# A change to a kernel

A Trainium2 kernel in raw Bass. Each change is traced through the code before it is run; then its result is given, and at the end why.

## The inputs

From the reference program:

~~~python
D_MODEL = 2048
BATCH = 1
SEQ = 512
DEPTH = 2
ROPE_THETA = 10000.0
ROPE_DIM = 64
Q_BLOCK = 128
NORM_EPS = 1e-6
NEG_INF = -1e30
DA_HEADS = 4
DA_QK_DIM = 64
DA_V_DIM = 128
DA_WIDTH = DA_HEADS * DA_V_DIM
DA_SUBLN_EPS = 1e-5
SW_HEADS = 16
SW_KV_HEADS = 2
SW_HEAD_DIM = 64
SW_WINDOW = 128
SW_WIDTH = SW_HEADS * SW_HEAD_DIM
SW_KV_WIDTH = SW_KV_HEADS * SW_HEAD_DIM
MLA_HEADS = 4
MLA_NOPE_DIM = 128
MLA_ROPE_DIM = 64
MLA_V_DIM = 128
MLA_Q_RANK = 512
MLA_KV_RANK = 512
MLA_WIDTH = MLA_HEADS * MLA_V_DIM
D_MIX = DA_WIDTH + SW_WIDTH + MLA_WIDTH
IN_SPLITS = (
    2 * DA_HEADS * DA_QK_DIM, 2 * DA_HEADS * DA_QK_DIM, DA_WIDTH, DA_WIDTH,
    SW_WIDTH, SW_KV_WIDTH, SW_KV_WIDTH, SW_WIDTH,
    MLA_Q_RANK, MLA_KV_RANK, MLA_ROPE_DIM, MLA_WIDTH,
)
D_IN = 5952
DEPTH_2 = 1
D_MIX_2 = D_MODEL
POOL_WIDTH = D_MIX_2 // 2
SSM_WIDTH = D_MIX_2 - POOL_WIDTH
POOL_WINDOWS = (2, 4, 8, 16)
N_POOL_GROUPS = len(POOL_WINDOWS)
POOL_GROUP = POOL_WIDTH // N_POOL_GROUPS
def setup_inputs(seed=0):
    out = dict(first_inputs(seed))
    for name, value in second_inputs(seed + 1).items():
        if name != "x":
            out[name + "_2"] = value
    return out
def setup_inputs(seed=0):
    import zlib
    import numpy as np
    out = dict(_drawn_inputs(seed))
    spreads = {}
    factors = {'diff_subln_w': 2.817,
     'sink_logits': 4.522,
     'mla_q_norm_w': 8.0,
     'mla_kv_norm_w': 8.0,
     'norm_gain_2': 8.0,
     'pool_scale_2': 23.295,
     'a_re_2': 64.0,
     'a_im_2': 62.968,
     'log_dt_2': 64.0,
     'b_re_2': 64.0,
     'b_im_2': 64.0,
     'c_re_2': 64.0,
     'c_im_2': 64.0,
     'final_gain_2': 7.711,
     'p_2': 8.0,
     'w_ple_2': 8.0,
     'w_ple_gate_2': 8.0}
    for name, (base, spread) in spreads.items():
        noise = np.random.default_rng([zlib.crc32(name.encode()), seed]).standard_normal(out[name].shape)
        drawn = base * np.exp(spread * noise) if base else spread * noise
        out[name] = __import__('jax').numpy.asarray(drawn.astype(out[name].dtype))
    for name, factor in factors.items():
        out[name] = (out[name] * factor).astype(out[name].dtype)
    return out
~~~

## The kernel

This version passes the check below. Parts that the changes do not touch are left out, as marked.

~~~python
from contextlib import ExitStack
import numpy as np
import concourse.bass as bass
from concourse import mybir
F32 = mybir.dt.float32
F32R = mybir.dt.float32r
BF16 = mybir.dt.bfloat16
I32 = mybir.dt.int32
ALU = mybir.AluOpType
ACT = mybir.ActivationFunctionType
AX = mybir.AxisListType.X
P = 128
T = 512
TT = T // P
D = 2048
KT = D // P
# ... lines 17 to 33 left out
PARAM_LAYOUT = [("pre", 32), ("post", 32), ("sub", 2), ("qn", 8), ("kvn", 8), ("gain2", 16), ("pscale", 8),
                ("dskip", 8), ("fgain", 16), ("sink", 32), ("lam4", 8)]
PARAM_COLS = sum(w for _, w in PARAM_LAYOUT)
POLE_COLS, SSM_COLS = 96, 3072
def feature_major(x):
    return np.asarray(x)[0].T.reshape(KT, P, T).transpose(1, 0, 2)
# ... lines 40 to 118 left out
        self.eng, self.sem, self.n, self.i, self.per = eng, sem, 0, None, 0
    def link(self, ins):
        ins.then_inc(self.sem, 1)
        self.n += 1
        self.eng.wait_ge(self.sem, self.n if self.i is None else self.i * self.per + self.n)
# ... lines 124 to 134 left out
def build_program(nc, x, positions, w_in, w_uq, w_ukv, w_out, p_2, w_in_2, w_pool_2, w_glu_2, w_out_2, w_ple_2,
                  w_ple_gate_2, params, ssm_params, consts, out):
    at, UNITS, ROUNDS = plan_units()
    with ExitStack() as ctx:
        def sb(name, shape, dt=F32):
            return ctx.enter_context(nc.sbuf_tensor(name, shape, dt))
        def sem(name):
            return ctx.enter_context(nc.semaphore(name))
        act_hi = sb("act_hi", [P, KT, T], F32R)
        act_lo = sb("act_lo", [P, KT, T], F32R)
        tiles = sb("tiles", [P, KT, T])
# ... lines 146 to 153 left out
        rstd = sb("rstd", [P, T])
# ... lines 155 to 174 left out
        wide = att[:, 0:8192].rearrange("p (k n) -> p k n", k=KT)
        last_sqs = [rstd[:], sq[:, 1]]
# ... lines 177 to 181 left out
        def C(name, i=0, n=None):
            o, w = c_at[name]
            return col[:, o + i:o + i + (n or 1)]
# ... lines 185 to 215 left out
        gemm_ps = ctx.enter_context(nc.psum_tensor("gemm_ps", [P, 2, T], F32))
        s_ps = ctx.enter_context(nc.psum_tensor("s_ps", [P, 2, T], F32))
        to_ps = ctx.enter_context(nc.psum_tensor("to_ps", [P, 4, T], F32))
        t_ps, o_ps = to_ps[:, 0:2], to_ps[:, 2:4]
        a_scores = [s_ps[:, :, :], to_ps[:, 1:3]]
        x_dram = nc.dram_tensor("x_scratch", [P, KT, T], F32).ap()
        gate_dram = nc.dram_tensor("gate_scratch", [P, KT, T], F32).ap()
        raw_in = [sem(f"raw_in{i}") for i in range(RING)]
        whi_done = sem("whi_done")
        wlo_done = sem("wlo_done")
        mm_done = sem("mm_done")
        bank_taken = [sem("bank0_taken"), sem("bank1_taken")]
        par_in = sem("par_in")
        x_in = [sem(f"x_in{c}") for c in range(4)]
        cst_in = sem("cst_in")
        ready = sem("ready")
        dve_own, act_own = sem("dve_own"), sem("act_own")
        hi_done, act_ready = sem("hi_done"), sem("act_ready")
        sq_done = sem("sq_done")
        ssq_in, ssq_out, sqrt_done, rstd_done = (sem(k) for k in ("ssq_in", "ssq_out", "sqrt_done", "rstd_done"))
        eps_set, last_sq = sem("eps_set"), sem("last_sq")
        rcol_tp, rcol_done = sem("rcol_tp"), sem("rcol_done")
        lat_in, lat_hi, lat_ready = sem("lat_in"), sem("lat_hi"), sem("lat_ready")
        rope_mm, roped = sem("rope_mm"), sem("roped")
        rot_in = [sem(f"rot_in{b}") for b in range(4)]
        gate_tanh, gate_done, gate_out = sem("gate_tanh"), sem("gate_done"), sem("gate_out")
        gates_in, x_back, x_out = sem("gates_in"), sem("x_back"), sem("x_out")
        xnew = sem("xnew")
        scores, shifted, maxed, exped, normed = (sem(k) for k in ("scores", "shifted", "maxed", "exped", "normed"))
        p_tp, p_copied, pv_done, o_taken = (sem(k) for k in ("p_tp", "p_copied", "pv_done", "o_taken"))
        kv_dup = sem("kv_dup")
        kv_taken, v_tp, v_in = sem("kv_taken"), sem("v_tp"), sem("v_in")
        ple_taken = sem("ple_taken")
        trig_in, trig_out = sem("trig_in"), sem("trig_out")
        lam_sum, lam_mm, lam_exp = sem("lam_sum"), sem("lam_mm"), sem("lam_exp")
        sub_sq, sub_mm, sub_var, sub_sqrt = sem("sub_sq"), sem("sub_mm"), sem("sub_var"), sem("sub_sqrt")
        y_ready, sq_sum = sem("y_ready"), sem("sq_sum")
        poles_in, ssm_in, ssm_tp, ssm_tpc = sem("poles_in"), sem("ssm_in"), sem("ssm_tp"), sem("ssm_tpc")
        ssm_exp, ssm_e0 = sem("ssm_exp"), sem("ssm_e0")
        turns_done, ang_done, trig_done, bu_done, bu_read = (sem(k) for k in (
            "turns_done", "ang_done", "trig_done", "bu_done", "bu_read"))
        state_done, ssm_y = sem("state_done"), sem("ssm_y")
        gelu_y, gelu_sq, gelu_in, gelu_tanh, gelu_done = (sem(k) for k in (
            "gelu_y", "gelu_sq", "gelu_in", "gelu_tanh", "gelu_done"))
        g_ready, gates_back, gates_scaled = sem("g_ready"), sem("gates_back"), sem("gates_scaled")
        pool_ready, pool_hi, pool_split = sem("pool_ready"), sem("pool_hi"), sem("pool_split")
# ... lines 262 to 267 stand in the diff
        for l in range(LAYERS):
            order += [f"cq{l}", f"ckv{l}", f"post{l}", f"x{l + 1}"]
        order += ["fin"]
        NORMS = {k: i for i, k in enumerate(order)}
        VERS, total = {}, 0
        for k, n_tiles in [("x0", 16), ("y0", 16), ("x1", 16), ("y1", 16), ("x2", 16), ("g", 8), ("y2", 16), ("h", 16)]:
            VERS[k] = total
            total += n_tiles
        SSQ = {"x0": 1, "cq0": 2, "ckv0": 3, "post0": 4, "x1": 5, "cq1": 6, "ckv1": 7, "post1": 8, "x2": 9, "fin": 10}
        def unit_end(key, units):
            return 2 * RING + 2 * (at[key][0] + units)
        ATT_ITEMS = 48
        FIRST = {"C": 0, "A": 16, "B": 32}
        SCALE = {"A": 64 ** -0.5, "B": 64 ** -0.5, "C": 192 ** -0.5}
        def item(l, br, m):
            return l * ATT_ITEMS + FIRST[br] + m, m // 4, m % 4
        LAST = 16 + 4
        HALF_AT = {br: {h + h // 6 if br != "B" else h: h for h in range(16)} for br in "CAB"}
        GATES_AT = {br: {9: 0, 18: 1} if br != "B" else {8: 0, 16: 1} for br in "CAB"}
        ROPES = {"C": 0, "A": 3, "B": 11}
        ROPE_N = 20
        ROPE_A = (0, 4, 1, 5, 2, 6, 3, 7)
        K_ROPE = (8, 11)
        B_SWAPPED = 7
        gate_rounds, gate_tile = [], []
        GATE_ROUNDS, SPILLED = 8, 4
        Y_ORDER = (12, 13, 14, 15, 0, 1, 2, 3, 4, 5, 6, 7, 8, 9, 10, 11)
        Y_UNITS = (3, 0, 1, 2)
        GROUPS = (1, 2, 3, 0)
        GATE_TURN = (8, 9, 10, 11, 12, 13, 14, 15, 0, 1, 2, 3, 4, 5, 6, 7)
        POOL_LAST = (2, 3, 0, 1)
        for l in range(LAYERS):
            for key, t0 in (("bg1", 8), ("bg0", 4), ("cg", 12), ("ag", 0)):
                for r in range(2):
                    gate_rounds.append(at[(key, l)][1] + r)
                    gate_tile.append(t0 + 2 * r)
        N_PAR = 2
        block = ctx.enter_context(nc.Block())
        @block.sync
        def _(sp):
            def slot_free(u):
                sp.wait_ge(wlo_done, u + 1)
            def load(u, slot, dst, src, inc=32):
                sp.dma_start(dst, src).then_inc(raw_in[slot], inc)
            def two_pairs(key, w, col0):
                u0 = at[key][0]
# ... lines 314 to 317 left out
            def wide_cols(key, w, col0, pairs, after=0):
                u0 = at[key][0] + 4 * after
                with sp.Fori(0, pairs) as i:
# ... lines 321 to 323 left out
            def rotate(l, br, views, first=0):
                for k, (t, sems) in enumerate(views, first):
                    n = l * ROPE_N + ROPES[br] + k
                    for s, v in sems:
                        sp.wait_ge(s, v)
                    if n >= 4:
                        sp.wait_ge(roped, n - 3)
                    for p in range(0, P, 32):
                        sp.dma_start(rot[n % 4][p:p + 32], t[p ^ 32:(p ^ 32) + 32]).then_inc(rot_in[n % 4], 16)
            for l in range(LAYERS):
# ... lines 334 to 356 left out
                if l:
                    sp.wait_ge(ssq_out, SSQ[f"x{l}"])
                rotate(l, "C", [(tiles[:, 9], [(bank_taken[0], at[("uq", l)][1] + 4)]),
                                (tiles[:, 10], [(bank_taken[1], at[("uq", l)][1] + 4)]),
                                (tiles[:, 8], [(bank_taken[1], at[("ckr", l)][1] + 2)])])
# ... lines 362 to 375 left out
                for n in range(8):
                    slot_free(u0 + n)
                    load(None, n % 4, wide_slot(w_raw, n % 4), w[:, 2 * n:2 * n + 2, A_V:A_V + 512])
                    if n in (4, 7):
                        sp.wait_ge(p_tp, l * ATT_ITEMS + 16)
# ... lines 381 to 395 left out
                for n in range(32):
                    slot_free(at[("wo", l)][0] + n)
                    k, c = Y_UNITS[n % 4] * UK, n // 4 * UC
                    load(None, n % 4, w_raw[:, n % 4], wo[:, k:k + UK, c:c + UC])
            w2 = w_in_2[0].rearrange("(k p) f -> p k f", p=P)
            two_pairs(("si", 0), w2, 2048)
            wide_cols(("si", 0), w2, 2048 + 2 * UC, 2, after=2)
            wide_cols(("sg", 0), w2, 3072, 4)
            wide_cols(("pg", 0), w2, 1024, 4)
            wide_cols(("pi", 0), w2, GROUPS[0] * UC, 3)
            wide_cols(("pi", 0), w2, GROUPS[3] * UC, 1, after=3)
            wg = w_glu_2[0].rearrange("(k p) f -> p k f", p=P)
            u0 = at[("glu", 0)][0]
            def wp_load(r):
                u = u0 + wp_unit(r)
                slot_free(u)
                load(None, u % RING, w_raw[:, u % RING, 0:2], w_pool_2[0, GROUPS[r]].rearrange("(k p) f -> p k f", p=P))
            def glu_load(r):
                for j in range(2):
                    u = u0 + glu_unit(r, j)
                    slot_free(u)
                    for half in range(2):
                        c = r * 128 + 1024 - half * 1024
                        load(None, u % RING, w_raw[:, u % RING, :, half * 128:half * 128 + 128],
                             wg[:, j * UK:(j + 1) * UK, c:c + 128], 16)
            wp_load(0)
            wp_load(1)
            glu_load(0)
            wp_load(2)
            glu_load(1)
            wp_load(3)
            for r in range(2, 8):
                glu_load(r)
            wo2 = w_out_2[0].rearrange("(k p) f -> p k f", p=P)
            wp = w_ple_2[0].rearrange("(k p) f -> p k f", p=P)
            u0 = at[("wo2", 0)][0]
            def ple_load(r):
                u = u0 + ple_unit(r)
                slot_free(u)
                load(None, u % RING, w_raw[:, u % RING, 0:2], wp[:, :, r * 256:r * 256 + 256])
            for i in range(8):
                for j in range(4):
                    u = u0 + wo2_unit(i, j)
                    slot_free(u)
                    load(None, u % RING, w_raw[:, u % RING], wo2[:, j * UK:(j + 1) * UK, i * UC:(i + 1) * UC])
                if i:
# ... lines 442 to 451 stand in the diff
        def _(pool):
            pool.nop().then_inc(wlo_done, RING)
            with pool.Fori(0, UNITS // RING) as i:
                for s in range(RING):
                    for half in range(2):
                        k = slice(2 * half, 2 * half + 2)
# ... lines 458 to 463 stand in the diff
            split_to = [0]
            def split_one(u, slot, turn):
                act.wait_ge(raw_in[slot], turn * 32 + 32)
                act.wait_ge(mm_done, u * 2 + 2)
                for k in range(0, UK, 2):
                    act.copy(w_hi[:, slot, k:k + 2], w_raw[:, slot, k:k + 2]).then_inc(whi_done, 1)
            def split_until(u):
                a, b = split_to[0], min(u, UNITS)
                while a < b and (a % RING or b - a < 2 * RING):
                    split_one(a, a % RING, a // RING)
                    a += 1
                if b > a:
                    n = (b - a) // RING
                    with act.Fori(0, n) as i:
                        for s in range(RING):
                            split_one(i * RING + (a + s), s, i + a // RING)
                    a += n * RING
                    while a < b:
                        split_one(a, a % RING, a // RING)
                        a += 1
                split_to[0] = max(split_to[0], b)
            def through(key, units):
                split_until(at[key][0] + units + RING)
            def root(norm):
                i, to = NORMS[norm], rstd_lat if norm[0] == "c" else rstd[:]
                act.wait_ge(eps_set, 1)
                act.activation(C("warm", i), C("eps"), ACT.Sqrt)
                act.wait_ge(ssq_out, i + 1)
                act.activation(to, o_ps[:, 0, :], ACT.Sqrt, bias=C("eps"),
                               scale=1.0 / (512 if norm[0] == "c" else D)).then_inc(sqrt_done, 1)
            def split_act(version, kt, src, scale):
                act.activation(act_hi[:, kt], src, ACT.Copy, scale=scale).then_inc(hi_done, 1)
            def gate_step(n, f):
                act.wait_ge(bank_taken[f], gate_rounds[n] + 2)
                if n:
                    act.wait_ge(gate_done, 2 * n)
                act.activation(tanh_g[:, f], gate[:, f], ACT.Tanh, scale=0.5).then_inc(gate_tanh, 1)
            def gate_store(n):
                act.wait_ge(gate_done, 2 * n + 2)
                act.dma_start(gate_dram[:, gate_tile[n]:gate_tile[n] + 2, :], gate[:, :, :]).then_inc(gate_out, 16)
            def exp_step(l, br, m):
                n, h, qb = item(l, br, m)
                b = n % 2
                sm = small[:, 32 * b:32 * b + 32]
                act.wait_ge(maxed, n + 1)
                if br != "B" and n >= 3:
                    act.wait_ge(p_tp, n - 2)
                if br == "B":
                    w0 = 0 if qb else 128
                    for j in range(4):
                        v = prob[n % 3][:, j * 256 + w0:(j + 1) * 256]
                        act.activation(v, v, ACT.Exp, bias=sm[:, 4 + j:5 + j], scale=SCALE[br],
                                       accum_out=sm[:, 8 + j:9 + j])
                    act.activation(sm[:, 12:16], sm[:, 16:20], ACT.Exp).then_inc(exped, 1)
                else:
                    nk = (qb + 1) * 128
                    for c in range(2 if br == "A" else 1):
                        src = s_ps[:, n % 2, 0:nk] if br == "C" else a_scores[n % 2][:, c, 0:nk]
                        last = act.activation(prob[n % 3][:, c * 512:c * 512 + nk], src, ACT.Exp,
                                              bias=sm[:, 4 + c:5 + c], scale=SCALE[br],
                                              accum_out=sm[:, 8 + c:9 + c])
                    last.then_inc(exped, 1)
            def pt_step(l, br, m):
# ... lines 527 to 531 left out
                if br == "B":
                    v = t_ps[:, :, :].rearrange("p a (s k q) -> p (a s) k q", s=2, k=2)
                    o = prob_t[:, b, :].rearrange("p (a k q) -> p a k q", a=4, k=2)
                    if qb:
                        act.copy(prob_t[:, b, :], t_ps[:, :, :].rearrange("p a n -> p (a n)")).then_inc(p_copied, 1)
                    else:
                        act.copy(o[:, :, 1], v[:, :, 1]).then_inc(p_copied, 1)
                else:
                    nk = (qb + 1) * 128
                    act.copy(prob_t[:, b, 0:nk], t_ps[:, 0, 0:nk]).then_inc(p_copied, 1)
            def split_y(l, i):
                kt = Y_ORDER[i]
                act.wait_ge(y_ready, KT * l + (4 if i < 4 else max(8, i + 1)))
                act.wait_ge(mm_done, unit_end(("ag", l), 8))
                act.activation(act_hi[:, kt], tiles[:, kt], ACT.Copy, scale=0.5).then_inc(hi_done, 1)
# ... lines 547 to 572 left out
            def split_x0(c):
# ... lines 574 to 576 left out
                for kt in range(4 * c, 4 * c + 4):
                    act.activation(act_hi[:, kt], tiles[:, kt], ACT.Copy, scale=C("pre", kt)).then_inc(hi_done, 1)
# ... lines 579 to 597 left out
            for l in range(LAYERS):
                through(("ckv", l), 4)
                root(f"cq{l}")
                for kt in range(4):
# ... lines 602 to 604 left out
                    act.copy(sub_hi[:, kt], tiles[:, 12 + kt]).then_inc(lat_hi, 1)
                through(("uq", l), 4)
                if l == 0:
# ... lines 608 to 611 left out
                    act.activation(C("elam", 0, 4), o_ps[:, 1, 0:4], ACT.Exp).then_inc(lam_exp, 1)
                through(("bg1", l), 2)
                root(f"ckv{l}")
                for kt in range(4):
                    act.wait_ge(lat_in, 8 * l + 4 + kt + 1)
                    act.wait_ge(mm_done, unit_end(("uq", l), 4))
                    act.copy(sub_hi[:, kt], tiles[:, kt]).then_inc(lat_hi, 1)
# ... lines 619 to 639 left out
                for i in range(4, KT):
                    split_y(l, i)
                act.wait_ge(y_ready, KT * (l + 1))
# ... lines 643 to 645 left out
                if l == LAYERS - 1:
# ... lines 647 to 654 left out
                    act.activation(half_sin, ang, ACT.Sin, scale=0.5)
# ... lines 656 to 663 left out
                for kt in range(KT):
                    act.wait_ge(xnew, KT * l + kt + 1)
                    act.wait_ge(mm_done, unit_end(("wo", l), 32))
                    act.activation(act_hi[:, kt], tiles[:, kt], ACT.Copy,
                                   scale=C("pre", 16 + kt) if l == 0 else C("gain2", kt)).then_inc(hi_done, 1)
# ... lines 669 to 679 left out
            def turns(n):
# ... lines 681 to 685 left out
                for h in range(2):
                    mark = own.mark(act.activation(s[:, h * CHUNKS:(h + 1) * CHUNKS], chunk_no, ACT.Identity,
                                                   bias=C("magic", 0), scale=scol[:, 1, 2 * n + h:2 * n + h + 1]))
                own.wait(mark)
                act.activation(s, s, ACT.Identity, bias=C("magic", 1)).then_inc(turns_done, 1)
            def trig(n):
# ... lines 692 to 694 left out
                act.activation(s, s, ACT.Sin, scale=TWO_PI_SAFE)
                act.activation(c, c, ACT.Sin, bias=C("half_pi"), scale=-TWO_PI_SAFE).then_inc(trig_done, 1)
            def gelu_square(k):
                act.wait_ge(gelu_y, k + 1)
                own.link(act.activation(o_ps[:, k % 2], tiles[:, 8 + k], ACT.Square))
                act.activation(o_ps[:, k % 2], o_ps[:, k % 2], ACT.Identity, bias=C("gelu_1"),
                               scale=0.044715).then_inc(gelu_sq, 1)
            def gelu(k):
                act.wait_ge(gelu_in, k + 1)
                act.activation(o_ps[:, k % 2], o_ps[:, k % 2], ACT.Tanh, scale=0.7978845608028654).then_inc(gelu_tanh, 1)
            def gates_out(r):
# ... lines 706 to 708 left out
                for f in range(2):
                    act.wait_ge(mm_done, unit_end(("sg", 0), 4 * r + 3) + f + 1)
                    act.copy(gate_raw[:, f], gemm_ps[:, f, :]).then_inc(bank_taken[f], 1)
# ... lines 712 to 745 left out
            act.dma_start(att[:, 0:8192].rearrange("p (k n) -> p k n", k=KT), gate_dram[:, :, :]).then_inc(gates_back, 16)
            def gate_tanh_step(nth):
# ... lines 748 to 752 left out
                act.activation(tanh_s[nth % 2][:], src, ACT.Tanh, scale=0.5).then_inc(gate_tanh, 1)
            def pool_split_hi(r):
                for k in range(2):
# ... lines 756 to 758 left out
                    act.copy(sub_hi[:, 2 * (r % 2) + k], tiles[:, 2 * GROUPS[r] + k]).then_inc(pool_hi, 1)
# ... lines 760 to 775 left out
            for k in range(8):
                act.activation(act_hi[:, k], tiles[:, 8 + k], ACT.Copy, scale=0.5).then_inc(hi_done, 1)
# ... lines 778 to 785 left out
            def split_y2(kt):
                if kt == 0:
                    act.wait_ge(y_ready, 2 * KT + 1)
                if kt == 8:
                    act.wait_ge(y_ready, 2 * KT + 2)
                    act.wait_ge(mm_done, unit_end(("glu", 0), 20))
                act.activation(act_hi[:, (kt + 8) % 16], tiles[:, kt], ACT.Copy,
                               scale=0.5 if kt < 8 else 0.25).then_inc(hi_done, 1)
            for r in range(8):
# ... lines 795 to 798 left out
                    act.wait_ge(bank_taken[1], at[("glu", 0)][1] + r + 1)
                else:
                    act.wait_ge(pool_ready, 8)
                act.activation(tanh2, gemm_ps[:, 0, :], ACT.Tanh, scale=0.5).then_inc(bank_taken[0], 1)
                if r < 4:
                    gate_tanh_step(8 + 2 * r)
                    gate_tanh_step(9 + 2 * r)
                through(("glu", 0), last + 1)
                if r >= 4:
                    split_y2(2 * r - 8)
                    split_y2(2 * r - 7)
            for kt in range(8, KT):
                split_y2(kt)
            act.dma_start(wide, x_dram[:, :, :]).then_inc(x_back, 16)
            act.dma_start(att[:, 8192:9216].rearrange("p (t d) -> p t d", t=4),
                          p_2[0, 0].rearrange("(t p) d -> p t d", p=P)).then_inc(p_in, 16)
            through(("wo2", 0), 4)
            for k in range(2):
                act.wait_ge(pt_tp, 1)
                act.copy(sub_hi[:, k], t_ps[:, k, :]).then_inc(pt_hi, 1)
            through(("wo2", 0), 38)
            act.wait_ge(mm_done, unit_end(("wo2", 0), 38))
            for kt in range(KT):
                act.wait_ge(bank_taken[kt % 2], at[("wo2", 0)][1] + kt // 2 + 2)
                act.copy(act_hi[:, kt], tiles[:, kt]).then_inc(hi_done, 1)
                if kt in (5, 9):
                    through(("wo2", 0), 39 + kt // 8)
            act.wait_ge(p_in, 16)
            act.wait_ge(pt_tp, 1)
            split_until(at[("pleg", 0)][0] + RING)
            with act.Fori(0, 7) as i:
                u0, r0 = at[("pleg", 0)]
                for s in range(RING - 1):
                    split_one(i * RING + (u0 + RING + s), s, i + (u0 + RING) // RING)
                for f in range(2):
                    if f:
                        split_one(i * RING + (u0 + 2 * RING - 1), RING - 1, i + (u0 + RING) // RING)
                    act.wait_ge(mm_done, i * 8 + (unit_end(("pleg", 0), 3) + f + 1))
                    act.wait_ge(pleg_tanh, i * 2 + (f + 1))
                    act.activation(sq[:, f], gemm_ps[:, f, :], ACT.Tanh, scale=0.5).then_inc(bank_taken[f], 1)
            for f in range(2):
                act.wait_ge(mm_done, unit_end(("pleg", 0), 31) + f + 1)
                act.wait_ge(pleg_tanh, 14 + f + 1)
                act.activation(sq[:, f], gemm_ps[:, f, :], ACT.Tanh, scale=0.5).then_inc(bank_taken[f], 1)
            for f in range(2):
                act.wait_ge(fin_in, f + 1)
# ... lines 845 to 850 stand in the diff
            tt, ts, stt = dve.tensor_tensor, dve.tensor_scalar, dve.scalar_tensor_tensor
            def round_done(key, last_unit, f):
                dve.wait_ge(mm_done, last_unit * 2 + (2 * RING + 2 * at[key][0] + f + 1))
            def take(f, dst, scale=rstd, ps=gemm_ps):
                if scale is None:
                    dve.tensor_copy(dst, gemm_ps[:, f, :]).then_inc(bank_taken[f], 1)
                else:
                    tt(dst, ps[:, f, :], scale[:], ALU.mult).then_inc(bank_taken[f], 1)
            def lo_part(version, kt, scale, place=None):
                dve.wait_ge(hi_done, VERS[version] + (kt if place is None else place) + 1)
                if scale is None:
                    ins = tt(act_lo[:, kt], tiles[:, kt], act_hi[:, kt].bitcast(F32), ALU.subtract)
                else:
                    ins = stt(act_lo[:, kt], tiles[:, kt], scale, act_hi[:, kt].bitcast(F32), ALU.mult, ALU.subtract)
                ins.then_inc(act_ready, 1)
            def square_sum(first):
                for kt in range(4):
                    t = tiles[:, first + kt]
                    if kt == 0:
                        own.link(tt(sq[:, 0], t, t, ALU.mult))
                    else:
                        own.link(tt(sq[:, 1], t, t, ALU.mult))
                        ins = tt(sq[:, 0], sq[:, 0], sq[:, 1], ALU.add)
                        if kt < 3:
                            own.link(ins)
                        else:
                            ins.then_inc(ssq_in, 1)
            def rms(norm):
                to = rstd_lat if norm[0] == "c" else rstd[:]
                dve.wait_ge(sqrt_done, NORMS[norm] + 1)
                dve.reciprocal(to, to).then_inc(rstd_done, 1)
                dve.wait_ge(rstd_done, NORMS[norm] + 1)
            def latent(l, which, first, gain):
                n0 = 8 * l + 4 * which
                for kt in range(5):
                    if kt < 4:
                        stt(tiles[:, first + kt], tiles[:, first + kt], C(gain, 4 * l + kt), rstd_lat,
                            ALU.mult, ALU.mult).then_inc(lat_in, 1)
                    if kt:
                        dve.wait_ge(lat_hi, n0 + kt)
                        tt(sub_lo[:, kt - 1], tiles[:, first + kt - 1], sub_hi[:, kt - 1].bitcast(F32),
                           ALU.subtract).then_inc(lat_ready, 1)
            def gate_take(n, key, r):
                for f in range(2):
                    round_done(key, 4 * r + 3, f)
# ... lines 896 to 898 left out
                    used = n // GATE_ROUNDS * KT + 2 * max(0, n % GATE_ROUNDS - SPILLED)
# ... lines 900 to 902 left out
            def gate_end(n):
                for f in range(2):
                    dve.wait_ge(gate_tanh, 2 * n + f + 1)
                    stt(gate[:, f], tanh_g[:, f], 1.0, gate[:, f], ALU.add, ALU.mult).then_inc(gate_done, 1)
# ... lines 907 to 930 left out
            def max_step(l, br, m):
# ... lines 932 to 937 left out
                if br == "B":
# ... lines 939 to 948 left out
                    own.link(stt(v(4), v(0), -SCALE[br], neg_sink, ALU.mult, ALU.min))
# ... lines 950 to 955 left out
            def norm_step(l, br, m):
# ... lines 957 to 962 left out
                if br == "B":
# ... lines 964 to 966 left out
                    own.link(dve.reciprocal(sm[:, 20:24], sm[:, 8:12]))
                    tt(p, p, sm[:, 20:24].unsqueeze(2).broadcast_to([P, 4, 256 - w0]), ALU.mult).then_inc(normed, 1)
                elif br == "A":
                    own.link(dve.reciprocal(sm[:, 20:22], sm[:, 8:10]))
                    own.link(ts(p1, p1, sm[:, 21:22], C("lam", l), ALU.mult, ALU.mult))
                    stt(p0, p0, sm[:, 20:21], p1, ALU.mult, ALU.subtract).then_inc(normed, 1)
                else:
                    own.link(dve.reciprocal(sm[:, 20:21], sm[:, 8:9]))
                    ts(p0, p0, sm[:, 20:21], None, ALU.mult).then_inc(normed, 1)
            def out_step(l, br, m):
# ... lines 977 to 980 left out
                if br == "B":
                    dve.tensor_copy(tiles[:, 4 + 2 * h:6 + 2 * h], o_ps[:, :, :]).then_inc(o_taken, 1)
                else:
                    dve.tensor_copy(tiles[:, (0 if br == "A" else 12) + h],
                                    o_ps[:, 1 if br == "A" else h % 2, :]).then_inc(o_taken, 1)
# ... lines 986 to 1003 left out
            for b in bank_taken:
                dve.nop().then_inc(b, 1)
# ... lines 1006 to 1012 left out
            def sum_squares(v):
                dve.wait_ge(sq_done, KT * (v + 1))
# ... lines 1015 to 1020 left out
            for kt in range(KT):
# ... lines 1022 to 1026 left out
            def trig_tables():
# ... lines 1028 to 1030 left out
                for i, t in enumerate((sin_t, cos_t)):
                    own.link(ts(turns, angle, 1 / TWO_PI, 0.25 * i, ALU.mult, ALU.add))
                    own.link(ts(turns, turns, MAGIC, -MAGIC, ALU.add, ALU.add))
                    own.link(stt(t[:], turns, -PI_1, angle, ALU.mult, ALU.add))
                    own.link(stt(t[:], turns, -PI_2, t[:], ALU.mult, ALU.add))
                    own.link(stt(t[:], turns, -PI_3, t[:], ALU.mult, ALU.add))
# ... lines 1037 to 1045 left out
            rms("x0")
# ... lines 1047 to 1051 left out
            def pole_angles():
# ... lines 1053 to 1058 left out
                own.link(stt(ang, tmp, -PI_1, ang, ALU.mult, ALU.add))
                own.link(stt(ang, tmp, -PI_2, ang, ALU.mult, ALU.add))
                own.link(stt(ang, tmp, -PI_3, ang, ALU.mult, ALU.add))
# ... lines 1062 to 1069 left out
                dve.reciprocal(den, den).then_inc(ssm_e0, 1)
            def pole_inputs():
# ... lines 1072 to 1074 left out
                own.link(stt(tmp, tmp, -2.0, mag, ALU.mult, ALU.mult))
                own.link(stt(n_re, mag, -1.0, tmp, ALU.add, ALU.add))
# ... lines 1077 to 1087 left out
            for l in range(LAYERS):
                if l:
                    rms(f"x{l}")
# ... lines 1091 to 1098 left out
                dve.nop().then_inc(bank_taken[0], 1)
                round_done(("ckr", l), 3, 1)
                take(1, tiles[:, 8], ps=t_ps)
                for r in range(2):
# ... lines 1103 to 1105 left out
                    if r == 0:
                        rms(f"cq{l}")
# ... lines 1108 to 1119 left out
                rms(f"ckv{l}")
# ... lines 1121 to 1125 left out
                rope(l, "C", [tiles[:, 9]])
# ... lines 1127 to 1133 left out
                        rope(l, "C", [tiles[:, 10], tiles[:, 8]], 1)
                for b, ps in enumerate((s_ps, o_ps)):
# ... lines 1136 to 1145 left out
                def av_take(b):
                    round_done(("av", l), 7, b)
                    for t in range(2):
                        ins = ts(tiles[:, 8 + 2 * b + t], (s_ps, o_ps)[b][:, t, :], C("rcol", 2 * b + t), None, ALU.mult)
# ... lines 1150 to 1169 left out
                own.link(dve.reciprocal(att[:, 2048:4096], att[:, 2048:4096]))
                own.link(stt(y4, y4, C("sub", l), att[:, 2048:4096].rearrange("p (k n) -> p k n", k=4),
                             ALU.mult, ALU.mult))
                for f, dst in enumerate((k_b, v_feat)):
                    round_done(("bkv", l), 3, f)
                    tt(dst, o_ps[:, f, :], rstd[:], ALU.mult).then_inc(kv_taken, 1)
# ... lines 1176 to 1184 left out
                dve.tensor_copy(v_b, o_ps[:, 0, :].rearrange("p (t n) -> p t n", t=4)).then_inc(v_in, 1)
# ... lines 1186 to 1197 left out
                dve.wait_ge(y_ready, KT * l + 8)
# ... lines 1199 to 1202 left out
                for i in range(8, KT + 1):
                    if i < KT:
                        kt = Y_ORDER[i]
                        tt(tiles[:, kt], tiles[:, kt], wide[:, kt], ALU.mult).then_inc(y_ready, 1)
                    if i > 8:
                        dve.wait_ge(y_ready, KT * l + i)
# ... lines 1209 to 1225 left out
                dve.nop().then_inc(ssq_in, 1)
# ... lines 1227 to 1229 left out
                rms(f"post{l}")
                dve.wait_ge(x_back, 16 * (l + 1))
                pre = [C("pre", 16 + kt) if l == 0 else C("gain2", kt) for kt in range(KT)]
                for kt in range(KT + 2):
                    if kt < KT:
                        if kt >= 14:
                            dve.wait_ge(bank_taken[kt % 2], at[("wo", l)][1] + 9)
                        own.link(tt(tiles[:, kt], tiles[:, kt], rstd[:], ALU.mult))
                        stt(tiles[:, kt], tiles[:, kt], C("post", 16 * l + kt), wide[:, kt],
                            ALU.mult, ALU.add).then_inc(xnew, 1)
                    if 1 <= kt <= KT:
                        dve.wait_ge(xnew, KT * l + kt)
                        lo_part(f"x{l + 1}", kt - 1, pre[kt - 1])
                    if kt > 2:
                        dve.wait_ge(sq_done, KT * (l + 1) + kt - 1)
# ... lines 1245 to 1248 left out
                dve.nop().then_inc(ssq_in, 1)
            rms(f"x{LAYERS}")
# ... lines 1251 to 1307 left out
            dve.tensor_copy(cst[:, 256:512], o_ps[:, 0, 0:256])
# ... lines 1309 to 1318 left out
            dve.nop().then_inc(ssm_tp, 1)
            HALVES = [slice(h * CHUNKS, (h + 1) * CHUNKS) for h in range(2)]
            def angles(n):
                c, s = cs_sn[n % 2]
                dve.wait_ge(turns_done, n + 1)
                for k in (1, 2):
                    for h, v in enumerate(HALVES):
                        mark = own.mark(stt(s[:, v], chunk_no, scol[:, k, 2 * n + h:2 * n + h + 1], s[:, v], ALU.mult,
# ... lines 1327 to 1331 left out
            def state_step(n):
# ... lines 1333 to 1372 left out
                dve.nop().then_inc(state_done, 1)
            def gelu_in_y(k):
                y = tiles[:, 8 + k]
                dve.wait_ge(ssm_y, 4 * k + 4)
                stt(y, y, C("dskip", k), o_ps[:, k % 2, :], ALU.mult, ALU.add).then_inc(gelu_y, 1)
            def gelu(k):
                dve.wait_ge(gelu_sq, k + 1)
                tt(o_ps[:, k % 2], o_ps[:, k % 2], tiles[:, 8 + k], ALU.mult).then_inc(gelu_in, 1)
            def gelu_end(k):
                y = tiles[:, 8 + k]
                dve.wait_ge(gelu_tanh, k + 1)
                stt(y, o_ps[:, k % 2], 1.0, y, ALU.add, ALU.mult).then_inc(gelu_done, 1)
            def wp_out(r):
                g = GROUPS[r]
                dve.wait_ge(g_ready, 8)
                for f in range(2):
                    round_done(("glu", 0), wp_unit(r), f)
                    stt(tiles[:, 2 * g + f], (s_ps, t_ps, o_ps, s_ps)[r][:, f, :], C("pscale", 2 * g + f),
                        gates_p[:, 2 * g + f], ALU.mult, ALU.mult).then_inc(wp_taken, 1)
            def pool_tile(k, nth):
# ... lines 1393 to 1399 left out
                stt(v, src, 1.0 / w, v, ALU.mult, ALU.subtract).then_inc(pool_ready, 1)
# ... lines 1401 to 1413 left out
            def silu_gate(nth):
# ... lines 1415 to 1418 left out
                stt(v, tanh_s[nth % 2][:], 1.0, v, ALU.add, ALU.mult).then_inc(g_ready, 1)
            def pool_round(r):
                for f in range(2):
# ... lines 1422 to 1425 left out
                    else:
                        tt(t, (s_ps, t_ps, o_ps)[r - 1][:, f, :], rstd[:], ALU.mult).then_inc(pool_in, 1)
# ... lines 1428 to 1433 left out
            def scale_gate(nth):
                n = GATE_TURN[nth]
                v = gates_s[:, n] if n < 8 else gates_p[:, n - 8]
                tt(v, v, rstd[:], ALU.mult).then_inc(gates_scaled, 1)
# ... lines 1438 to 1464 left out
            for k in range(8):
                dve.wait_ge(hi_done, VERS["g"] + k + 1)
                stt(act_lo[:, k], tiles[:, 8 + k], 0.5, act_hi[:, k].bitcast(F32), ALU.mult,
# ... lines 1468 to 1476 left out
            def lo_y2(kt):
                slot = (kt + 8) % 16
                dve.wait_ge(hi_done, VERS["y2"] + kt + 1)
                stt(act_lo[:, slot], tiles[:, kt], 0.5 if kt < 8 else 0.25, act_hi[:, slot].bitcast(F32),
                    ALU.mult, ALU.subtract).then_inc(act_ready, 1)
            for r in range(8):
# ... lines 1483 to 1485 left out
                stt(tiles[:, 8 + r], tanh2, 1.0, gemm_ps[:, 1, :], ALU.add, ALU.mult).then_inc(bank_taken[1], 1)
# ... lines 1487 to 1500 left out
                if r == 2:
                    dve.wait_ge(wp_taken, 8)
                    dve.nop().then_inc(y_ready, 1)
                if r >= 4:
                    lo_y2(2 * r - 8)
                    lo_y2(2 * r - 7)
            for kt in range(8, KT):
                lo_y2(kt)
            dve.wait_ge(x_back, 16 * (LAYERS + 1))
            def add_residual(i):
                for f in range(2):
                    round_done(("wo2", 0), wo2_unit(i, 3), f)
                    k = 2 * i + f
                    tt(tiles[:, k], gemm_ps[:, f, :], wide[:, k], ALU.add).then_inc(bank_taken[f], 1)
            def ple_take(r):
                round_done(("wo2", 0), ple_unit(r), 1)
                for f in range(2):
                    dve.wait_ge(bank_taken[f], at[("wo2", 0)][1] + r + 2)
                dve.tensor_copy(wide[:, 2 * r:2 * r + 2], (s_ps, o_ps)[r % 2][:, :, :]).then_inc(ple_taken, 1)
            for k in range(2):
                dve.wait_ge(pt_hi, k + 1)
                tt(sub_lo[:, k], t_ps[:, k, :], sub_hi[:, k].bitcast(F32), ALU.subtract).then_inc(pt_ready, 1)
            for i in range(8):
                add_residual(i)
                if 1 <= i < 7:
                    ple_take(i - 1)
            for kt in range(KT):
                lo_part("h", kt, None)
            ple_take(6)
            ple_take(7)
            dve.wait_ge(ple_taken, 8)
            own.link(dve.memset(cos_t[:], 0.0))
            for f in range(2):
                dve.nop().then_inc(pleg_tanh, 1)
            with dve.Fori(0, 7) as i:
                own.enter(i, 6)
                for f in range(2):
                    at_k = bass.ds(i * 1024 + f * 512, T)
                    w, t = wide_flat[:, at_k], tiles_flat[:, at_k]
                    dve.wait_ge(bank_taken[f], i + (at[("pleg", 0)][1] + 2))
                    stt(w, sq[:, f], 1.0, w, ALU.add, ALU.mult).then_inc(pleg_tanh, 1)
                    dve.wait_ge(pleg_tanh, i * 2 + (f + 3))
                    own.link(stt(t, w, 0.5, t, ALU.mult, ALU.add))
                    own.link(tt(sin_t[:], t, t, ALU.mult))
                    own.link(tt(cos_t[:], cos_t[:], sin_t[:], ALU.add))
            own.leave(7)
            dve.nop().then_inc(ssq_in, 1)
            for f in range(2):
                w, t = wide[:, 14 + f], tiles[:, 14 + f]
                dve.wait_ge(bank_taken[f], 7 + (at[("pleg", 0)][1] + 2))
# ... lines 1551 to 1559 stand in the diff
            sub_op = (sub_hi, sub_lo)
            def product(ps, left_hi, left_lo, right_hi, right_lo, first, last):
                pe.matmul(ps, left_hi, right_hi, start=first, stop=False, skip_group_check=True)
                pe.matmul(ps, left_hi, right_lo, start=False, stop=False, skip_group_check=True)
                return pe.matmul(ps, left_lo, right_hi, start=False, stop=last, skip_group_check=True)
            def unit(u, slot, rnd, banks, op, k0, nk, first, last, ps=gemm_ps, ready=None):
                pe.wait_ge(wlo_done, u + (RING + 1))
                for f, jobs in enumerate(banks):
                    if jobs is None:
                        continue
                    if first and jobs and rnd is not None:
                        pe.wait_ge(bank_taken[f], rnd[f] + 1)
                    for n, job in enumerate(jobs):
                        for k in range(nk):
                            st, en = first and k == 0, last and k == nk - 1
                            if ready is not None and f == 0:
                                pe.wait_ge(act_ready, ready + k + 1)
                            a_hi, a_lo = op[0][:, k0 + k], op[1][:, k0 + k]
                            if job[0] == "f":
                                mm = product(ps[:, f, :], job[1](w_hi[:, slot, k]), job[1](w_lo[:, slot, k]),
                                             a_hi, a_lo, st, en)
                            else:
                                _, t, c, w, o = job
                                mm = product(gemm_ps[:, f, o:o + w], a_hi[:, t * 128:(t + 1) * 128],
                                             a_lo[:, t * 128:(t + 1) * 128], w_hi[:, slot, k, c:c + w],
                                             w_lo[:, slot, k, c:c + w], st and n == 0, en)
                    if len(banks) == 1:
                        mm.then_inc(mm_done, 2)
                    elif jobs:
                        mm.then_inc(mm_done, 1)
            def cols(c, n=128):
                return ("f", lambda w: w[:, c:c + n])
            PAIR = [[cols(0)], [cols(128)]]
            def tokens_unit(u, slot, op, k0, first, last):
                pe.wait_ge(wlo_done, u + (RING + 1))
                hi, lo = wide_slot(w_hi, slot), wide_slot(w_lo, slot)
                for t in range(TT):
                    for k in range(2):
                        a_hi, a_lo = (v[:, k0 + k, t * 128:(t + 1) * 128] for v in op)
                        mm = product((s_ps, o_ps)[t // 2][:, t % 2, :], a_hi, a_lo, hi[:, k], lo[:, k],
                                     first and k == 0, last and k == 1)
                    if t % 2:
                        mm.then_inc(mm_done, 1)
            def one_pair(key, p, j, op=wide_op, banks=PAIR, order=(0, 1, 2, 3), ps=gemm_ps, tiles_of=None):
                u0, r0 = at[key]
                unit(p * 4 + (u0 + j), j, [p + r0, p + r0] if ps is gemm_ps else None, banks, op,
# ... lines 1606 to 1614 left out
            def ones_product(norm, squares=(sq[:, 0],), lasts=0):
                pe.wait_ge(ssq_in, SSQ[norm])
                for i, s in enumerate(squares):
                    if i:
                        pe.wait_ge(last_sq, lasts + i)
                    mm = pe.matmul(o_ps[:, 0, :], ones[:], s, start=i == 0, stop=i == len(squares) - 1)
# ... lines 1621 to 1704 left out
            def pv_step(l, br, m):
# ... lines 1706 to 1715 left out
                if br == "B":
                    g = h // 2
                    for s in range(2):
                        for a in range(2):
                            for k in range(0 if qb else 1, 2):
                                mm = pe.matmul(o_ps[64 * a:64 * a + 64, s, q],
# ... lines 1722 to 1724 left out
                else:
                    v0 = 8 if br == "A" else 4
                    for k in range(qb + 1):
                        mm = pe.matmul(o_ps[:, 1 if br == "A" else h % 2, q], tiles[:, v0 + k, h * 128:(h + 1) * 128],
# ... lines 1729 to 1741 left out
            pe.nop().then_inc(mm_done, 2 * RING)
            for l in range(LAYERS):
# ... lines 1744 to 1762 left out
                pe.wait_ge(rstd_done, NORMS[f"x{l}"] + 1)
                for t in range(TT):
                    mm = pe.transpose(t_ps[:, 0, t * 128:(t + 1) * 128], rstd[:, t * 128:(t + 1) * 128], ident)
# ... lines 1766 to 1769 left out
                if l == 0:
                    pe.wait_ge(lam_sum, 1)
                    pe.matmul(o_ps[:, 1, 0:4], ones[0:64, :], C("prod", 0, 4)[0:64], start=True, stop=True)\
# ... lines 1773 to 1820 left out
                for j in range(4):
                    unit(at[("bkv", l)][0] + j, j, None, PAIR, wide_op, j * UK, UK, j == 0, j == 3, o_ps)
# ... lines 1823 to 1826 left out
                for j in range(4):
                    one_pair(("bq", l), 1, j)
                    if j == 1:
                        pe.wait_ge(kv_taken, 2 * l + 2)
                        for t in range(TT):
                            mm = pe.transpose(o_ps[:, 0, t * 128:(t + 1) * 128], v_feat[:, t * 128:(t + 1) * 128], ident)
# ... lines 1833 to 1866 left out
            for n in range(32):
                k, q = n // 4, n % 4
                for r in range(2):
                    mm = pe.matmul(o_ps[32 * q:32 * q + 32, 0, 32 * k:32 * k + 32], bd[:, r, k, 32 * q:32 * q + 32],
# ... lines 1871 to 1895 left out
            def outputs_step(m):
# ... lines 1897 to 1902 left out
                for h in range(2):
                    q = 2 * (m % 2) + h
                    ch = slice(32 * q, 32 * q + 32)
                    y = o_ps[ch, k % 2, :].rearrange("p (j e) -> p e j", e=2)
# ... lines 1907 to 1937 left out
            for j in range(4):
                one_pair(("pi", 0), 3, j, ps=o_ps)
            def wp_product(r):
# ... lines 1941 to 1946 left out
                unit(u, u % RING, None, PAIR, sub_op, 2 * (r % 2), 2, True, True, (s_ps, t_ps, o_ps, s_ps)[r])
# ... lines 1948 to 1968 left out
            def ple_product(r):
# ... lines 1970 to 1972 left out
                unit(u, u % RING, None, PAIR, sub_op, 0, 2, True, True, (s_ps, o_ps)[r % 2])
# ... lines 1974 to 1991 left out
            ones_product("fin", [cos_t[:], rstd[:], sin_t[:]], 2 * LAYERS)
_INS = ["x", "positions", "w_in", "w_uq", "w_ukv", "w_out", "p_2", "w_in_2", "w_pool_2", "w_glu_2", "w_out_2",
        "w_ple_2", "w_ple_gate_2"]
def kernel(**inputs):
# ... lines 1996 to 2009 left out
    args.append(nc.dram_tensor("out_dram", (P, KT, T), _mybir.dt.float32, kind="ExternalOutput").ap())
# ... lines 2011 to 2013 left out
~~~

## The check

Each version is built for the chip and then run in the instruction-level simulator with its race detector on. The run must end, and the outputs must be finite and agree with the reference within bounds. A version can fail by a data race, a semaphore race, a deadlock, NaN or inf, wrong values, a read of memory that it has not written, or a refusal by the build. The simulator fills memory that was never written with NaN and refuses most reads of bytes that still belong to an earlier tile.

## Change 1, to the kernel above

~~~diff
--- before.py
+++ after.py
@@ -262,6 +262,7 @@
         pool_in = sem("pool_in")
         p_in, pt_tp, pt_hi, pt_ready = sem("p_in"), sem("pt_tp"), sem("pt_hi"), sem("pt_ready")
         wp_taken, pleg_tanh = sem("wp_taken"), sem("pleg_tanh")
+        fin_gained, pool_scaled = sem("fin_gained"), sem("pool_scaled")
         fin_in, fin_scaled, fin_out = sem("fin_in"), sem("fin_scaled"), sem("fin_out")
         NORMS = {}
         order = ["x0"]
@@ -442,10 +443,15 @@
                     ple_load(i - 1)
             ple_load(7)
             wide_cols(("pleg", 0), w_ple_gate_2[0].rearrange("(k p) f -> p k f", p=P), 0, 8)
-            for c in range(4):
-                sp.wait_ge(fin_scaled, 4 * c + 4)
-                sp.dma_start(out[:, 4 * c:4 * c + 4, :], tiles[:, 4 * c:4 * c + 4, :]).then_inc(fin_out, 16)
-            sp.wait_ge(fin_out, 64)
+            for c in range(6):
+                sp.wait_ge(fin_scaled, 2 * c + 2)
+                sp.dma_start(out[:, 2 * c:2 * c + 2, :], tiles[:, 2 * c:2 * c + 2, :]).then_inc(fin_out, 16)
+                if c % 2:
+                    k = 12 + c // 2 if c < 5 else 14
+                    sp.wait_ge(pool_scaled, c // 2 + 1 if c < 5 else 4)
+                    n = 1 if c < 5 else 2
+                    sp.dma_start(out[:, k:k + n, :], tiles[:, k:k + n, :]).then_inc(fin_out, 16)
+            sp.wait_ge(fin_out, 144)
             sp.wait_ge(x_out, 32 * LAYERS)
             sp.wait_ge(gate_out, 16 * (SPILLED * LAYERS + 8))
         @block.gpsimd
@@ -458,6 +464,9 @@
                         pool.wait_ge(whi_done, i * (2 * RING) + (2 * s + half + 1))
                         ins = pool.tensor_tensor(w_lo[:, s, k], w_raw[:, s, k], w_hi[:, s, k].bitcast(F32), ALU.subtract)
                     ins.then_inc(wlo_done, 1)
+            pool.wait_ge(fin_gained, 5)
+            for kt in range(12, KT):
+                pool.tensor_tensor(tiles[:, kt], tiles[:, kt], rstd[:], ALU.mult).then_inc(pool_scaled, 1)
         @block.scalar
         def _(act):
             own = Chain(act, act_own)
@@ -845,6 +854,9 @@
                 act.wait_ge(ssq_in, SSQ["fin"])
                 act.activation((rstd, sin_t)[f][:], tiles[:, 14 + f], ACT.Square).then_inc(last_sq, 1)
             root("fin")
+            for kt in range(12, KT):
+                own.link(act.activation(tiles[:, kt], tiles[:, kt], ACT.Copy, scale=C("fgain", kt)))
+                act.nop().then_inc(fin_gained, 1)
         @block.vector
         def _(dve):
             own = Chain(dve, dve_own)
@@ -1551,9 +1563,12 @@
                 stt(w, sq[:, f], 1.0, w, ALU.add, ALU.mult).then_inc(pleg_tanh, 1)
                 dve.wait_ge(pleg_tanh, 14 + f + 3)
                 stt(t, w, 0.5, t, ALU.mult, ALU.add).then_inc(fin_in, 1)
-            rms("fin")
-            for kt in range(KT):
-                stt(tiles[:, kt], tiles[:, kt], C("fgain", kt), rstd[:], ALU.mult, ALU.mult).then_inc(fin_scaled, 1)
+            dve.wait_ge(sqrt_done, NORMS["fin"] + 1)
+            dve.reciprocal(o_ps[:, 1, :], rstd[:]).then_inc(rstd_done, 1)
+            dve.wait_ge(rstd_done, NORMS["fin"] + 1)
+            dve.tensor_copy(rstd[:], o_ps[:, 1, :]).then_inc(fin_gained, 1)
+            for kt in range(12):
+                stt(tiles[:, kt], tiles[:, kt], C("fgain", kt), o_ps[:, 1, :], ALU.mult, ALU.mult).then_inc(fin_scaled, 1)
         @block.tensor
         def _(pe):
             wide_op = (act_hi, act_lo)
~~~

### Trace

1. The diff, hunk by hunk.
- Hunk 1 adds semaphores `fin_gained` and `pool_scaled`.
- Hunk 2 (SP) replaces four stores of four tiles by six stores of two tiles (0 to 11, on `fin_scaled`) and three stores of tiles 12 to 15 (on `pool_scaled`). The last wait is `fin_out` 144.
- Hunk 3 (GpSimd) waits on `fin_gained` 5, then multiplies `tiles[:, 12..15]` by `rstd`, incrementing `pool_scaled`.
- Hunk 4 (ScalarE), after `root("fin")`, scales `tiles[:, 12..15]` by `fgain` through `own.link`; a `nop` increments `fin_gained` each time.
- Hunk 5 (VectorE) drops `rms("fin")`, writes the reciprocal of `rstd` to `o_ps[:, 1, :]`, copies it back into `rstd` (incrementing `fin_gained`), and scales tiles 0 to 11 from `o_ps[:, 1, :]`.

2. SP loop by hand. Do the stores cover all tiles, and can each wait be met?
- c=0: `fin_scaled` 2, tiles 0:2.
- c=1: `fin_scaled` 4, tiles 2:4; k=12, `pool_scaled` 1, tile 12.
- c=3: `fin_scaled` 8, tiles 6:8; k=13, `pool_scaled` 2, tile 13.
- c=5: `fin_scaled` 12, tiles 10:12; k=14, n=2, `pool_scaled` 4, tiles 14:16.
VectorE gives 12 increments and GpSimd 4. Nine DMAs times 16 make 144, the full total, so the final wait needs every store landed. All 16 tiles are stored once.

3. `fin_gained` has two producers: four increments from ScalarE and one from VectorE. Can different increments meet the wait? The only wait is `pool.wait_ge(fin_gained, 5)`, and 5 is the sum of all of them. No subset reaches it.

4. The increment on `act.nop()`. The Trainium skill, PSUM — Partial Sum Buffer, states that an increment on a trailing nop is not a completion signal, since the sequencer waits only for dispatch. Does the nop fire early here? `link` runs `ins.then_inc(self.sem, 1)` and then `self.eng.wait_ge(self.sem, ...)`, so ScalarE waits on the activation's own completion increment before reaching the nop. That wait closes it, and GpSimd sees tiles 12 to 15 already scaled.

5. ScalarE's new accesses to tiles 12 to 15 against earlier writers.
- Tiles 14 and 15 are last written by `stt(t, w, 0.5, t, ...).then_inc(fin_in, 1)`, and ScalarE ran `act.wait_ge(fin_in, f + 1)` for both.
- Tiles 12 and 13 are written and squared in trip i=6 (`at_k` offsets 6144 and 6656) under `own.link`. Then `dve.nop().then_inc(ssq_in, 1)` follows, and ScalarE has `act.wait_ge(ssq_in, SSQ["fin"])`, value 10.
- ScalarE's own Square reads of tiles 14 and 15 increment `last_sq` on completion. `ones_product("fin", ..., 2 * LAYERS)` waits `last_sq` 5 and 6 by the formula `lasts + i` with i=1, 2 and lasts=4, and `root` waits `ssq_out` 10. The line that increments `ssq_out` is left out. With `root` behind that product, the overwrite follows the reads.

6. PSUM banks. `to_ps` has four rows of 512 fp32, 2 KiB each, one bank per row. `o_ps[:, 0]` is row 2 and `o_ps[:, 1]` is row 3. ScalarE's root reads row 2, and VectorE writes row 3 only after `sqrt_done` 10 (`NORMS["fin"]` = 9). The earlier reader of row 3 is `ple_take(7)`, copying `o_ps[:, :, :]`, and `dve.wait_ge(ple_taken, 8)` lies between. TensorE's last product targets row 2 and precedes the root. After this only VectorE touches row 3, so no two engines share the bank.

7. Operand legality. The reciprocal writes fp32 to PSUM, a 4-byte dtype. Each new `stt` has one PSUM tensor input. GpSimd's operands `tiles` and `rstd` are both SBUF tensors, shape [128, 512]. `C("fgain", kt)` is a one-column scale as in `C("gain2", kt)`, with kt up to 15 in a width of 16. All are allowed.

8. The chain on `rstd` and row 3.
- ScalarE writes the root into `rstd`, signalled by `sqrt_done`; the reciprocal waits for it.
- `dve.wait_ge(rstd_done, 10)` follows the reciprocal's own increment, the tenth, as in the removed `rms`. It orders the copy and all twelve `stt` reads of row 3 after the write, and the copy's overwrite of `rstd` after the reciprocal's read.
- TensorE's read of `rstd` as a square comes before the root.
- GpSimd reads `rstd` after the copy's increment, part of the 5.
The twelve `stt` do not read `rstd`, so the copy needs no wait before them. Both waits of the removed `rms("fin")` are kept.

9. VectorE's tiles 0 to 11. Their last writes are linked inside the loop, and the new `stt` instructions touch disjoint tiles from those of ScalarE and GpSimd. In the old code VectorE also wrote 12 to 15; now it does not.

10. GpSimd neighbours. The Trainium skill, GPSIMD Engine Reference, warns that consecutive Pool instructions are no barrier between Q7 cores. The four multiplies use different tiles, each core keeps to its own partitions, and `rstd` is only read. For partial waits on `pool_scaled` (1, then 2): all increments come from one engine, each on completion. The Trainium skill, TensorE page, gives GpSimd as strict FIFO per Q7 core, and an instruction completes when all eight cores finish, so tile 12 is done on every core before tile 13 is. Value 1 therefore names tile 12. Where the shared port with VectorE blocks one side for an instruction, it costs time only.

11. Cycles of waits. GpSimd leaves its loop once `whi_done` is complete, which ScalarE supplies before its final section. ScalarE's root needs TensorE, which needs `wlo_done`, `ssq_in` and `last_sq`, none dependent on `fin_gained`. SP waits last on everything. The ScalarE chain count at this point depends on lines left out; the printed ScalarE loops use no `own` call. No cycle appears.

12. Values. Old: tile × fgain × 1/root. New for 12 to 15: (tile × fgain) × 1/root in two fp32 steps, the same product. The squares of 14 and 15 were taken before the gain is applied (step 5), so the norm is unchanged.

13. Weighing. No fault follows from the printed lines. The riskiest new access is GpSimd's read of tiles 12 to 15 and `rstd` behind a semaphore with two producers, partly raised by nops. It is closed by `pool.wait_ge(fin_gained, 5)`, the full total, together with the wait inside `own.link`. The remaining doubt is how the detector treats that shared semaphore. The version is forecast to pass.

Verdict before the run: it passes the check (chance of passing: 82 in 100).

### Result

The version passed the check. It also gave the right result on a Trainium2 chip.

## Why change 1 passed

A near version failed with a data race:

~~~text
PsumBankConflict: PSUM bank conflict (core 0): Activation READ(to_ps) and the earlier DVE READ(to_ps) both use PSUM bank 7, partitions 0-31, and nothing orders them: the earlier instruction is DVE instruction #1958 and engine Activation is only synchronized with DVE instructions through #1946.
[cut]
~~~

From that version to this one:

~~~diff
--- before.py
+++ after.py
@@ -858,6 +858,4 @@
                 own.link(act.activation(tiles[:, kt], tiles[:, kt], ACT.Copy, scale=C("fgain", kt)))
                 act.nop().then_inc(fin_gained, 1)
-            act.wait_ge(rstd_done, NORMS["fin"] + 1)
-            act.copy(rstd[:], o_ps[:, 1, :]).then_inc(fin_gained, 1)
         @block.vector
         def _(dve):
@@ -1569,4 +1567,5 @@
             dve.reciprocal(o_ps[:, 1, :], rstd[:]).then_inc(rstd_done, 1)
             dve.wait_ge(rstd_done, NORMS["fin"] + 1)
+            dve.tensor_copy(rstd[:], o_ps[:, 1, :]).then_inc(fin_gained, 1)
             for kt in range(12):
                 stt(tiles[:, kt], tiles[:, kt], C("fgain", kt), o_ps[:, 1, :], ALU.mult, ALU.mult).then_inc(fin_scaled, 1)
~~~

The easiest place to break was `o_ps[:, 1, :]`, the last row of `to_ps`, which holds the reciprocal and is read 13 times afterwards: one copy and twelve `stt`. The Trainium skill, PSUM — Partial Sum Buffer, states the deciding rule: two engines may not access one bank and quadrant at once, reads against reads included. The message applies the same rule.

The line that keeps it right is `dve.tensor_copy(rstd[:], o_ps[:, 1, :]).then_inc(fin_gained, 1)`. It leaves every read of the reciprocal in that bank on VectorE, behind `dve.wait_ge(rstd_done, NORMS["fin"] + 1)`.

The near version made that copy on ScalarE, `act.copy(rstd[:], o_ps[:, 1, :])`, after waiting only on `rstd_done`. That wait orders the copy after the reciprocal's write, but not against the twelve `stt` reading the same bank. The message names an Activation read and a DVE read of `to_ps` in bank 7, with ScalarE synchronized through #1946 and the DVE read at #1958. The gap of 12 makes #1946 likely the reciprocal and #1958 likely the last `stt`. Those `stt` stand in the passing kernel too, with no second engine on the bank. The near version on a chip: not run.

The other risk, GpSimd's reads, is closed by `pool.wait_ge(fin_gained, 5)`, the full count of 4 + 1, with each `nop` behind the wait in `own.link`.

The trace in hindsight. Step 6 decided it: after the root "only VectorE touches row 3", which is exactly the property that the near version lost. Steps 3 and 4 closed the shared semaphore.

Step 11 is false as worded: "the printed ScalarE loops use no `own` call". The loop `for h in range(2)` in `turns` calls `own.mark`; the claim holds for the `act.Fori` loops.

Steps 5 and 6 rested on the left-out increment of `ssq_out` and on `LAYERS` being 2; step 11 rested on the left-out chain count. The pass settles those, and the doubt in step 13 about a semaphore with two producers. The counts 144, 5, 9, 10, 6144 and 6656 recount correctly.

To carry over. When a change parks a value in PSUM and spreads the following work over several engines, list every engine that touches that bank, readers included. A wait on the writer alone does not order a ScalarE read against later VectorE reads of the same bank.
